# A change to a kernel

A Trainium2 kernel in raw Bass. Each change is traced through the code before it is run; then its result is given, and at the end why.

## The inputs

From the reference program:

~~~python
D_MODEL = 1024
BATCH = 1
SEQ = 256
DEPTH = 1
GRID_W = 64
HEAD_DIM = 64
N_HEADS_DIL = 8
N_HEADS_NA = 8
WIDTH_DIL = N_HEADS_DIL * HEAD_DIM
WIDTH_NA = N_HEADS_NA * HEAD_DIM
DIL_PATTERNS = ((128, 1), (512, 4), (2048, 16))
QUERY_BLOCK = 64
NA_ROWS_MAX = 8
NA_COLS = 16
T5_BUCKETS = 32
T5_MAX_DISTANCE = 1024
D_FF = 2816
CONV_WIDTH = 3
RMS_EPS = 1e-6
IN_SPLITS = (WIDTH_DIL, WIDTH_DIL, WIDTH_DIL, WIDTH_NA, WIDTH_NA, WIDTH_NA, D_MODEL, D_MODEL)
IN_COLS = sum(IN_SPLITS)
DEPTH_2 = 2
MOBA_HEADS = 8
MOBA_BLOCK = 256
MOBA_TOPK = 3
SB_HEADS = 8
MLA_HEADS = 8
MLA_Q_LORA = 256
MLA_KV_LORA = 128
MLA_NOPE = 64
MLA_ROPE = 32
MLA_V = 64
MLA_QK = MLA_NOPE + MLA_ROPE
ROPE_THETA = 500000.0
PARTIAL_ROT = HEAD_DIM // 4
Q_BLOCK = 128
N_BRANCH = 3
BRANCH_W = 512
N_SUB = 3
EPS = 1e-6
MOBA_W = MOBA_HEADS * HEAD_DIM
SB_W = SB_HEADS * HEAD_DIM
SPLIT_1 = 3 * MOBA_W
SPLIT_2 = SPLIT_1 + 3 * SB_W
SPLIT_3 = SPLIT_2 + MLA_Q_LORA
SPLIT_4 = SPLIT_3 + MLA_KV_LORA
def setup_inputs(seed=0):
    out = dict(first_inputs(seed))
    for name, value in second_inputs(seed + 1).items():
        if name != "x":
            out[name + "_2"] = value
    return out
def setup_inputs(seed=0):
    import zlib
    import numpy as np
    out = dict(_drawn_inputs(seed))
    spreads = {}
    factors = {'g_mix': 5.625, 'g_ffn': 3.05, 'conv_b': 5.983, 'mla_q_norm_2': 5.852}
    for name, (base, spread) in spreads.items():
        noise = np.random.default_rng([zlib.crc32(name.encode()), seed]).standard_normal(out[name].shape)
        drawn = base * np.exp(spread * noise) if base else spread * noise
        out[name] = __import__('jax').numpy.asarray(drawn.astype(out[name].dtype))
    for name, factor in factors.items():
        out[name] = (out[name] * factor).astype(out[name].dtype)
    return out
~~~

## The kernel

This version passes the check below. Parts that the changes do not touch are left out, as marked.

~~~python
from contextlib import ExitStack
import numpy as np
import concourse.bass as bass
from concourse import mybir
F32 = mybir.dt.float32
F32R = mybir.dt.float32r
ACT = mybir.ActivationFunctionType
ALU = mybir.AluOpType
P = 128
SEQ = 256
D = 1024
KT = D // P
HEADS = 8
HD = 64
D_FF = 2816
FT = D_FF // P
FD = FT // 2
GRID_W = 64
ROWS = SEQ // GRID_W
LAYERS = 2
# ... lines 21 to 25 left out
CH = 16 * P
RAW = 3
# ... lines 28 to 33 stand in the diff
              + [f"branch.{n}.{h}" for n in range(2) for h in range(2)])
MIX_HEAD = ["moba." + n for n in QKV[:4]]
# ... lines 36 to 49 left out
NAMES = chunk_names()
AT = {n: c for c, n in enumerate(NAMES)}
CHUNKS = len(NAMES)
# ... lines 53 to 68 left out
    at = [-1] * ADA_START
# ... lines 70 to 87 left out
    at, out = 0, {}
# ... lines 89 to 96 left out
CCOL, NCCOL = columns(("ident", P), ("ones", P), ("causal", TRI))
# ... lines 98 to 103 left out
        self.count, self.seen = 0, {}
    def up(self, *labels, n=1):
        self.count += n
        for label in labels:
            self.seen[label] = self.count
        return self.sem, n
    def at(self, label):
        return self.sem, (1 if self.known is None else self.known[label])
def program(nc, d, known):
    with ExitStack() as ctx:
        def sb(name, shape, dt=F32, scope=ctx):
            return scope.enter_context(nc.sbuf_tensor(name, shape, dt))
        raw = sb("raw", [P, RAW, CH])
        sb("weight_shift", [P, 56])
        hi = [sb(f"hi{i}", [P, CH], F32R) for i in range(SPLIT)]
        lo = [sb(f"lo{i}", [P, CH], F32R) for i in range(SPLIT)]
# ... lines 120 to 122 left out
        h_hi = sb("h_hi", [P, KT, SEQ], F32R)
        h_lo = sb("h_lo", [P, KT, SEQ], F32R)
        work_all = sb("work", [P, 4, 2 * SEQ])
        work = [work_all[:, i, :] for i in range(4)]
# ... lines 127 to 132 left out
        mod = ada_out
        gain = sb("gain", [P, 2 * 8 + LAYERS * 24])
        post_gain = sb("post_gain", [P, LAYERS * 24])
        half_b = sb("half_b", [P, LAYERS, 24])
        eps = sb("eps", [P, 1])
        total = sb("total", [P, 2, 2])
        total_of_half = sb("total_of_half", [P, 2])
        factor = sb("factor", [P, 2])
# ... lines 141 to 143 left out
        with ExitStack() as scope:
            act_hi = sb("act_hi", [P, FT, SEQ], F32R, scope)
            act_lo = sb("act_lo", [P, FT, SEQ], F32R, scope)
            flat_f = sb("flat_f", [P, KT, SEQ], F32, scope)
# ... lines 148 to 153 stand in the diff
            br_lo = sb("br_lo", [P, 12, SEQ], F32R, scope)
            gates_a = sb("gates_a", [P, 12, SEQ], F32, scope)
            with ExitStack() as inner:
                gates_b = sb("gates_b", [P, 8, SEQ], F32, inner)
            lat = sb("lat", [P, 4, SEQ], F32, scope)
            lat_sq = sb("lat_sq", [P, 3, SEQ], F32, scope)
# ... lines 160 to 165 stand in the diff
            obr_lo = sb("obr_lo", [P, 8, SEQ], F32R, scope)
            ogates = sb("ogates", [P, 16, SEQ], F32, scope)
            bcon = sb("bcon", [P, NBCOL], F32, scope)
            bias = [sb(f"bias{i}", [P, 2 * SEQ], F32, scope) for i in range(3)]
# ... lines 170 to 172 left out
        att = ctx.enter_context(nc.psum_tensor("att", [P, 4, 512], F32))
# ... lines 174 to 177 left out
        def signal(name):
            signals[name] = Signal(ctx.enter_context(nc.semaphore(name)), name, known)
            return signals[name]
        s_cond_in, s_x_in, s_par_in, s_con_in = signal("cond_in"), signal("x_in"), signal("par_in"), signal("con_in")
        s_bcon_in, s_lpar_in, s_dcon_in = signal("bcon_in"), signal("lpar_in"), signal("dcon_in")
        s_arrived = [signal(f"arrived{i}") for i in range(RAW)]
        s_ada_in = [signal(f"ada_in{i}") for i in range(ADA_START)]
        s_bias_in = [signal(f"bias_in{i}") for i in range(3)]
        s_row_out, s_row_in, s_last_in = signal("row_out"), signal("row_in"), signal("last_in")
        s_cond_b_in = signal("cond_b_in")
        s_out_stored = signal("out_stored")
        s_eps_made = signal("eps_made")
        s_mm, s_scored, s_turned, s_pv = signal("mm"), signal("scored"), signal("turned"), signal("pv")
# ... lines 191 to 196 stand in the diff
        s_lo, s_taken_v, s_ada_used, s_mods = signal("lo"), signal("taken_v"), signal("ada_used"), signal("mods")
# ... lines 198 to 204 stand in the diff
        ident = con[:, CCOL["ident"]]
        ones = con[:, CCOL["ones"]]
        def two(ap):
            return ap.rearrange("p (a t) -> p a t", a=2)
# ... lines 209 to 228 left out
        def by_token(ap):
            return ap.rearrange("p a t -> p (a t)").rearrange("p (u n) -> p u n", u=2)
        def row_of(tag):
            if tag == "out":
                return flat2(oa[:, 8:12, :])
            return flat2(ra[:, 0:4, :]) if tag[2:] == "post1" else ffn_row[:]
        turned_at = [pt[:], nps[:], att[:, 0, :], att[:, 1, :]]
        def turned_tile(t):
            return work[t // 2][:, t % 2 * SEQ:(t % 2 + 1) * SEQ]
        def across(t):
            return turned_at[t // 2][:, t % 2 * SEQ:(t % 2 + 1) * SEQ]
# ... lines 240 to 284 left out
        def _(eng):
# ... lines 286 to 306 left out
            eng.dma_start(cs[:], d["cond"][:, D:2 * D].to_broadcast([P, D])).then_inc(*s_cond_b_in.up(1, n=16))
            turned_row("down", mod[:, 40:48])
            eng.dma_start(last_row[:], d["g_final"].to_broadcast([P, D])).then_inc(*s_last_in.up("g", n=16))
# ... lines 310 to 313 left out
            eng.wait_ge(*s_last_in.at("g"))
            eng.wait_ge(*s_row_in.at("1.post2"))
        @block.tensor
        def _(eng):
            mm = nc.tensor.matmul
            def three(out, w_hi, w_lo, a_hi, a_lo, start, stop, skip=False):
                mm(out, w_hi, a_hi, start=start, stop=False, skip_group_check=skip)
                mm(out, w_hi, a_lo, start=False, stop=False, skip_group_check=skip)
                return mm(out, w_lo, a_hi, start=False, stop=stop, skip_group_check=skip)
            def free_bank(unit):
                if unit in BEFORE:
# ... lines 325 to 344 stand in the diff
                out = free_bank((c, 0))
                s = c % SPLIT
# ... lines 347 to 351 left out
                ins.then_inc(*s_mm.up((c, 0), c))
            def branch(name):
                l, _, n, half = name.split(".")
# ... lines 355 to 358 left out
                eng.wait_ge(*s_lo.at(c))
# ... lines 360 to 381 left out
            def latent_kv(name):
# ... lines 383 to 385 left out
                for part in range(4):
# ... lines 387 to 396 left out
                    ins.then_inc(*s_mm.up((c, part), *([c] if part == 3 else [])))
            def chunk(name):
# ... lines 399 to 405 left out
                elif name.split(".")[-1][0] == "v":
                    tm(name)
# ... lines 408 to 439 stand in the diff
                        eng.wait_ge(*s_h.at((l + ".merged", t // 2)))
                by_rows(l + ".out", 4, h_hi, h_lo, ready)
            def down(stage):
                def ready(t):
                    eng.wait_ge(*s_act.at((stage, t)))
                by_rows(stage, FD, act_hi, act_lo, ready)
# ... lines 446 to 463 stand in the diff
                    kind, h = heads[s]
                    if s >= 2:
# ... lines 466 to 572 left out
            def mixing(l, heads, slots, extra):
                n = len(heads)
                scored = []
                for s in range(max(n + 2, len(slots))):
# ... lines 577 to 584 left out
                    if s in extra:
                        extra[s]()
# ... lines 587 to 614 stand in the diff
                fm(f"{l}.moba.q1")
                mixing(l, MIX_HEADS, MIX_SLOTS, {
# ... lines 617 to 626 stand in the diff
            act = nc.scalar.activation
            def split(c):
                if c >= CHUNKS:
                    return
                eng.wait_ge(*s_arrived[c % RAW].at(c))
                if c >= SPLIT:
                    eng.wait_ge(*s_mm.at(c - SPLIT))
                act(hi[c % SPLIT][:], raw[:, c % RAW, :], ACT.Copy).then_inc(*s_hi.up(c))
            def log_exp():
                nc.scalar.preload_act_table_set("natural_log_exp_and_others")
            def root(tag, a, total_at, rest):
                nc.scalar.drain()
# ... lines 639 to 692 stand in the diff
                c = AT[name]
                bank = lin[:, BANK[(c, 0)], :]
                eng.wait_ge(*s_mm.at((c, 0)))
                if kind == "gate":
# ... lines 697 to 700 left out
                    else:
                        if k == 0:
                            eng.wait_ge(*s_halved.at(l))
                        for j in range(2):
                            ins = act(out[:, j, :], bank[:, j * SEQ:(j + 1) * SEQ],
                                      ACT.Identity if k < RAW_GATES else ACT.Tanh,
                                      bias=half_b[:, int(l), 2 * k + j:2 * k + j + 1], scale=0.5)
# ... lines 708 to 794 left out
            def silu_gate(stage, k):
                c = AT[f"{stage}.{k}"]
# ... lines 797 to 803 stand in the diff
            eng.dma_start(con[:], d["con"]).then_inc(*s_con_in.up("con", n=16))
# ... lines 805 to 807 left out
            eng.wait_ge(*s_eps_made.at("eps"))
            log_exp()
            for a in range(2):
                act(att[:, 2:4, :], two(x[:, a, :]), ACT.Square, accum_out=total[:, a, 0:1])
                root("norm1", a, 0, eps[:, 0:1])
                nc.scalar.drain()
                act(by_token(work_all)[:, a, :], x[:, a, :], ACT.Identity, scale=factor[:, a:a + 1]).then_inc(
# ... lines 815 to 819 left out
            for n in ("q0", "k0"):
                take(f"o.dil.{n}")
# ... lines 822 to 830 stand in the diff
                c = AT[f"o.up.{k}"]
                eng.wait_ge(*s_mm.at((c, 0)))
# ... lines 833 to 839 left out
                act(work[2 + k % 2][:, 0:SEQ], work[k % 2][:, SEQ:2 * SEQ], ACT.Gelu_apprx_tanh).then_inc(
                    *s_gated.up(("o.up", k)))
            eng.wait_ge(*s_cond_b_in.at(1))
# ... lines 843 to 851 stand in the diff
                    silu_gate(l + ".up0", k)
# ... lines 853 to 860 stand in the diff
                    take(f"{l}.moba.{n}")
                    split(AT[f"{l}.moba.{n}"] + SPLIT)
                def square_q():
                    nc.scalar.drain()
                    act(lat_sq[:, 0:2, :], lat[:, 0:2, :], ACT.Square).then_inc(
                        *s_squared.up((l + ".lat", 0)))
                def square_kv():
                    nc.scalar.drain()
                    act(lat_sq[:, 2, :], lat[:, 2, :], ACT.Square).then_inc(
                        *s_squared.up((l + ".lat", 1)))
                def latent_r():
# ... lines 872 to 874 left out
                    nc.scalar.drain()
                    act(rs[:], rs[:], ACT.Exp, scale=-0.5).then_inc(*s_r.up(l + ".lat"))
                def latent_first():
                    eng.wait_ge(*s_lat.at(l))
                    act(lat_hi, lat[:, 0:3, :], ACT.Copy).then_inc(*s_lat_hi.up(l))
                def tanh_of(k):
                    out = gate_tiles(l, 2 * k, 2)
                    nc.scalar.drain()
# ... lines 883 to 885 left out
                }, {
# ... lines 887 to 889 left out
                    17: [lambda: tanh_of(0)], 18: [lambda: tanh_of(1)], 19: [lambda: tanh_of(2)],
# ... lines 891 to 900 stand in the diff
                    silu_gate(l + ".up2", k)
# ... lines 902 to 908 stand in the diff
            tt, ts, stt = ve.tensor_tensor, ve.tensor_scalar, ve.scalar_tensor_tensor
            ada_done = []
            def split(c):
                if c >= CHUNKS:
                    return
# ... lines 914 to 919 stand in the diff
                ve.tensor_tensor_reduce(out=w, in0=w, in1=cs[:], scale=1.0, scalar=0.0,
                                        op0=ALU.mult, op1=ALU.add,
                                        accum_out=ada_out[:, h:h + 1]).then_inc(*s_ada_used.up(h))
# ... lines 923 to 927 left out
            def shift_and_gain(tag, a, b, g, out):
                assert a + 16 <= len(ada_done)
                ve.drain()
                tt(mod[:, a:a + 16], ada_out[:, a:a + 16], b, ALU.add)
                ve.drain()
                stt(out, mod[:, a + 8:a + 16], 1.0, g, ALU.add, ALU.mult).then_inc(*s_mods.up(tag))
                ve.drain()
# ... lines 935 to 939 left out
            def layer_post(l, s):
                a = ADA_ONCE + ADA_LAYER * int(l) + 24 * s + 16
                assert a + 8 <= len(ada_done)
                ve.drain()
                tt(mod[:, a:a + 8], ada_out[:, a:a + 8], lpar[:, int(l), 24 * s + 16:24 * s + 24], ALU.add)
                ve.drain()
# ... lines 946 to 948 left out
                ve.drain()
                ts(out, out, 1.0 if s == 1 else 0.5, None, ALU.mult).then_inc(*s_mods.up(f"row {l}.post{s}"))
            def gate_of(a, tag):
                assert a + 8 <= len(ada_done)
                ve.drain()
                tt(mod[:, a:a + 8], ada_out[:, a:a + 8], par[:, PCOL["b_ada"]][:, a:a + 8], ALU.add).then_inc(
                    *s_mods.up("row " + tag))
            def modulated(tag, g):
# ... lines 957 to 1021 stand in the diff
                if s >= 2:
                    eng.wait_ge(*s_turned.at((l, s - 2)))
                for t in range(2):
                    if kind in ("dil", "na"):
                        cols, add = slice(t * SEQ, (t + 1) * SEQ), bias[s % 3]
                    else:
                        cols, add = slice(t * P, (2 * t + 1) * P), con[:, CCOL["causal"]]
                    ins = ve.tensor_tensor_reduce(out=work[s % 2][:, cols], in0=att[:, s % 2, cols], in1=add[:, cols],
                                                  scale=1.0, scalar=3e38, op0=ALU.add, op1=ALU.min,
                                                  accum_out=mn[:, s % 2, t:t + 1])
# ... lines 1032 to 1200 left out
            ve.drain()
            mixing("o", ONCE_HEADS, "dil.v0", ONCE_SLOTS, {12: [lambda: gate_of(16, "out")]})
            shift_and_gain("o.1", 24, par[:, PCOL["b_ada"]][:, 24:40], par[:, PCOL["g_ffn"]], gain[:, 8:16])
# ... lines 1204 to 1234 stand in the diff
                for k in range(FT):
                    swiglu(l + ".up0", l + ".down0", k)
# ... lines 1237 to 1248 stand in the diff
                for i, name in enumerate(("q0", "k0", "v0")):
                    split(AT[f"{l}.moba.{name}"] + SPLIT)
# ... lines 1251 to 1253 left out
                mixing(l, MIX_HEADS, "moba.q1", MIX_SLOTS, {
                    0: [lambda: rotate_moba(l, "q1")], 1: [lambda: rotate_moba(l, "k1")], 8: [lambda: layer_post(l, 1)],
                    12: [lambda: latents(l), lambda: rotate_mla_k(l), lambda: latents_second(l)],
# ... lines 1257 to 1266 stand in the diff
                    swiglu(l + ".up2", l + ".down2", k)
# ... lines 1268 to 1280 stand in the diff
    f = np.float32
    t = np.arange(SEQ)
# ... lines 1283 to 1295 left out
    count = (np.abs(rel) <= 64) * 1 + (rel % 4 == 0) * 1 + (rel % 16 == 0) * 1
# ... lines 1297 to 1304 left out
        half = n_rot // 2
# ... lines 1306 to 1320 left out
    kk, n = w.shape
    return w.reshape(kk // P, P, n // P, P).transpose(2, 1, 0, 3)
def fm_chunks(w, order=None):
# ... lines 1324 to 1427 left out
~~~

## The check

Each version is built for the chip and then run in the instruction-level simulator with its race detector on. The run must end, and the outputs must be finite and agree with the reference within bounds. A version can fail by a data race, a semaphore race, a deadlock, NaN or inf, wrong values, a read of memory that it has not written, or a refusal by the build. The simulator fills memory that was never written with NaN and refuses most reads of bytes that still belong to an earlier tile.

## Change 1, to the kernel above

~~~diff
--- before.py
+++ after.py
@@ -28,6 +28,8 @@
 SPLIT = 3
 NADA = 3
 TRI = 3 * P
+HALF = CH // 2
+BR_SHIFT = 72
 QKV = ["q0", "k0", "v0", "q1", "k1", "v1"]
 ONCE_HEAD = ["dil." + n for n in QKV[:3]]
 ONCE_SLOTS = (["dil." + n for n in QKV[3:]] + ["na." + n for n in QKV] + [f"gate.{k}" for k in range(8)]
@@ -148,6 +150,7 @@
             ffn_row = sb("ffn_row", [P, D], F32, scope)
             last_row = sb("last_row", [P, D], F32, scope)
         with ExitStack() as scope:
+            sb("br_shift", [P, BR_SHIFT], F32, scope)
             ra = sb("ra", [P, 15, SEQ], F32, scope)
             rb = sb("rb", [P, 12, SEQ], F32, scope)
             br_hi = sb("br_hi", [P, 12, SEQ], F32R, scope)
@@ -160,6 +163,7 @@
             turn = sb("turn", [P, 2, SEQ], F32, scope)
             rs, lat_hi, lat_lo = turn, br_hi[:, 8:11, :], br_lo[:, 8:11, :]
         with ExitStack() as scope:
+            sb("obr_shift", [P, BR_SHIFT], F32, scope)
             oa = sb("oa", [P, 12, SEQ], F32, scope)
             ob = sb("ob", [P, 12, SEQ], F32, scope)
             obr_hi = sb("obr_hi", [P, 8, SEQ], F32R, scope)
@@ -191,6 +195,7 @@
         s_summed, s_rotated, s_across = signal("summed"), signal("rotated"), signal("across")
         s_hi, s_taken_a, s_silu = signal("hi"), signal("taken_a"), signal("silu")
         s_squared, s_r, s_h_hi, s_part_a = signal("squared"), signal("r"), signal("h_hi"), signal("part_a")
+        s_whole = signal("whole")
         s_exped, s_pt_copied, s_logged, s_w = signal("exped"), signal("pt_copied"), signal("logged"), signal("w")
         s_o_hi, s_gated, s_conved, s_lat_hi = signal("o_hi"), signal("gated"), signal("conved"), signal("lat_hi")
         s_tanh, s_merged_hi = signal("tanh"), signal("merged_hi")
@@ -198,7 +203,7 @@
         s_maxed, s_normed, s_o_taken, s_sp, s_d = (signal("maxed"), signal("normed"), signal("o_taken"),
                                                    signal("sp"), signal("d"))
         s_part_v, s_h, s_x = signal("part_v"), signal("h"), signal("x_made")
-        s_z, s_scaled = signal("z"), signal("scaled")
+        s_scaled, s_h_hi_v = signal("scaled"), signal("h_hi_v")
         s_act, s_taps, s_merged, s_rot, s_lat = (signal("act_made"), signal("taps"), signal("merged"), signal("rot"),
                                                  signal("lat_made"))
         s_lat_lo, s_halved = signal("lat_lo"), signal("halved")
@@ -325,20 +330,43 @@
                     before = BEFORE[unit]
                     eng.wait_ge(*(s_taken_v if taken_by_vector(before) else s_taken_a).at(before))
                 return lin[:, BANK[unit], :]
-            def fm(name, tag=None):
+            def fm(name):
                 c = AT[name]
                 eng.wait_ge(*s_lo.at(c))
                 out = free_bank((c, 0))
                 s = c % SPLIT
-                order = ([(j, t) for j in range(2) for t in range(KT)] if tag is None else
-                         [(j, t) for t in range(KT) for j in range(2)])
-                for j, t in order:
-                    if tag is not None and j == 0:
-                        eng.wait_ge(*s_h.at((tag, t)))
-                    b = slice((j * KT + t) * P, (j * KT + t + 1) * P)
-                    ins = three(out[:, j * SEQ:(j + 1) * SEQ], hi[s][:, b], lo[s][:, b], h_hi[:, t, :], h_lo[:, t, :],
-                                t == 0 and (tag is None or j == 0), t == KT - 1, skip=tag is not None)
+                for j in range(2):
+                    for t in range(KT):
+                        b = slice((j * KT + t) * P, (j * KT + t + 1) * P)
+                        ins = three(out[:, j * SEQ:(j + 1) * SEQ], hi[s][:, b], lo[s][:, b], h_hi[:, t, :],
+                                    h_lo[:, t, :], t == 0, t == KT - 1)
                 ins.then_inc(*s_mm.up((c, 0), c))
+            def fm_first(tag, *names):
+                outs = []
+                for i, name in enumerate(names):
+                    c = AT[name]
+                    eng.wait_ge(*s_lo.at(c))
+                    out = free_bank((c, 0))
+                    outs.append(out)
+                    for t in (0, 2, 1, 3, 4, 5, 6, 7):
+                        if i == 0:
+                            eng.wait_ge(*(s_h_hi_v if t in (2, 3) else s_h_hi).at((tag, t)))
+                        for j in range(2):
+                            b = slice((j * KT + t) * P, (j * KT + t + 1) * P)
+                            o = out[:, j * SEQ:(j + 1) * SEQ]
+                            mm(o, hi[c % SPLIT][:, b], h_hi[:, t, :], start=t == 0 and j == 0, stop=False,
+                               skip_group_check=True)
+                            mm(o, lo[c % SPLIT][:, b], h_hi[:, t, :], start=False, stop=False, skip_group_check=True)
+                for i, name in enumerate(names):
+                    c = AT[name]
+                    for t in (4, 5, 6, 7, 0, 1, 2, 3):
+                        if i == 0:
+                            eng.wait_ge(*s_h.at((tag, t)))
+                        for j in range(2):
+                            b = slice((j * KT + t) * P, (j * KT + t + 1) * P)
+                            ins = mm(outs[i][:, j * SEQ:(j + 1) * SEQ], hi[c % SPLIT][:, b], h_lo[:, t, :], start=False,
+                                     stop=t == 3, skip_group_check=True)
+                    ins.then_inc(*s_mm.up((c, 0), c))
             def tm(name):
                 c = AT[name]
                 eng.wait_ge(*s_lo.at(c))
@@ -408,32 +436,35 @@
                 else:
                     fm(name)
             def by_rows(stage, count, a_hi, a_lo, ready):
-                for k in range(count):
+                def one(k, kk, a):
+                    t = 2 * k + kk
+                    s = AT[f"{stage}.{k}"] % SPLIT
+                    tokens = slice(a * P, (a + 1) * P)
+                    for i, (act, w) in enumerate(((a_hi, hi), (a_hi, lo), (a_lo, hi))):
+                        for n in range(2):
+                            ins = mm(att[:, 2 * a + n, :], act[:, t, tokens],
+                                     w[s][:, kk * D + n * 512:kk * D + (n + 1) * 512], start=t == 0 and i == 0,
+                                     stop=t == 2 * count - 1 and i == 2)
+                    return ins
+                for k in range(count - 2):
                     c = AT[f"{stage}.{k}"]
                     eng.wait_ge(*s_lo.at(c))
-                    s = c % SPLIT
-                    def one(kk, a):
-                        t = 2 * k + kk
-                        tokens = slice(a * P, (a + 1) * P)
-                        for i, (act, w) in enumerate(((a_hi, hi), (a_hi, lo), (a_lo, hi))):
-                            for n in range(2):
-                                ins = mm(att[:, 2 * a + n, :], act[:, t, tokens],
-                                         w[s][:, kk * D + n * 512:kk * D + (n + 1) * 512], start=t == 0 and i == 0,
-                                         stop=t == 2 * count - 1 and i == 2)
-                        return ins
-                    if k < count - 1:
+                    for kk in range(2):
+                        ready(2 * k + kk)
+                        for a in range(2):
+                            ins = one(k, kk, a)
+                    ins.then_inc(*s_mm.up(c))
+                for a in range(2):
+                    for k in (count - 2, count - 1):
+                        c = AT[f"{stage}.{k}"]
                         for kk in range(2):
-                            ready(2 * k + kk)
-                            for a in range(2):
-                                ins = one(kk, a)
-                        ins.then_inc(*s_mm.up(c))
-                    else:
-                        ready(2 * k)
-                        ready(2 * k + 1)
-                        for a in range(2):
-                            for kk in range(2):
-                                ins = one(kk, a)
-                            ins.then_inc(*s_mm.up((stage, a), *([c] if a else [])))
+                            if a == 0:
+                                eng.wait_ge(*s_lo.at(c))
+                                ready(2 * k + kk)
+                            ins = one(k, kk, a)
+                        if a == 1 and k == count - 2:
+                            ins.then_inc(*s_mm.up(c))
+                    ins.then_inc(*s_mm.up((stage, a), *([c] if a else [])))
             def out_proj(l):
                 def ready(t):
                     if t % 2 == 0:
@@ -446,18 +477,22 @@
             def keep_busy(n):
                 for _ in range(n):
                     mm(lin[:, 0, 0:SEQ], ones, con[:, 0:SEQ], start=True, stop=True)
-            def turn_tokens(tag, buf):
-                for a in range(2):
-                    for t in range(KT):
-                        if a == 0 and t == 0:
-                            eng.wait_ge(*(s_part_a if tag == "norm1" else s_part_v).at((tag, 0)))
-                        if a == 1 and t % 2 == 0:
-                            by = s_part_a if tag == "norm1" or t in (0, 4) else s_part_v
-                            eng.wait_ge(*by.at((tag, 1, t // 2)))
-                        ins = nc.tensor.transpose(across(t)[:, a * P:(a + 1) * P], by_token(buf)[:, a, t * P:(t + 1) * P],
-                                                  ident)
-                        if a and t % 2:
-                            ins.then_inc(*s_across.up((tag, t // 2)))
+            def turn_tokens(tag, buf, a):
+                for t in range(KT):
+                    if a == 0 and t == 0:
+                        eng.wait_ge(*(s_part_a if tag == "norm1" else s_part_v).at((tag, 0)))
+                    if a == 1 and t % 2 == 0:
+                        by = s_part_a if tag == "norm1" or t in (0, 4) else s_part_v
+                        eng.wait_ge(*by.at((tag, 1, t // 2)))
+                    ins = nc.tensor.transpose(across(t)[:, a * P:(a + 1) * P], by_token(buf)[:, a, t * P:(t + 1) * P],
+                                              ident)
+                    if a and t % 2:
+                        ins.then_inc(*s_across.up((tag, t // 2)))
+            def into_h(tag, buf, n, m):
+                keep_busy(n)
+                turn_tokens(tag, buf, 0)
+                keep_busy(m)
+                turn_tokens(tag, buf, 1)
             def scores(l, heads, *steps):
                 products = []
                 for s in steps:
@@ -587,28 +622,26 @@
                     if s < len(slots):
                         chunk(f"{l}.{slots[s]}")
             eng.wait_ge(*s_con_in.at("con"))
-            turn_tokens("norm1", work_all)
-            fm("o.dil.q0", "norm1")
+            into_h("norm1", work_all, 0, 0)
+            fm_first("norm1", "o.dil.q0")
             fm("o.dil.k0")
             tm("o.dil.v0")
             mixing("o", ONCE_HEADS, ONCE_SLOTS, {})
             out_proj("o")
-            keep_busy(8)
-            turn_tokens("norm2", oa[:, 0:8, :])
-            for k in range(FT):
-                fm(f"o.up.{k}", "norm2" if k == 0 else None)
+            into_h("norm2", oa[:, 0:8, :], 5, 4)
+            fm_first("norm2", "o.up.0", "o.up.1")
+            for k in range(2, FT):
+                fm(f"o.up.{k}")
             down("o.down")
             eng.wait_ge(*s_dcon_in.at("dcon"))
             for l in map(str, range(LAYERS)):
-                keep_busy(14 if l == "0" else 8)
-                turn_tokens(l + ".pre0", flat_f)
-                for k in range(FT):
-                    fm(f"{l}.up0.{k}", l + ".pre0" if k == 0 else None)
+                into_h(l + ".pre0", flat_f, 8 if l == "0" else 5, 8 if l == "0" else 4)
+                fm_first(l + ".pre0", f"{l}.up0.0", f"{l}.up0.1")
+                for k in range(2, FT):
+                    fm(f"{l}.up0.{k}")
                 down(l + ".down0")
-                keep_busy(8)
-                turn_tokens(l + ".pre1", flat_f)
-                fm(f"{l}.moba.q0", l + ".pre1")
-                fm(f"{l}.moba.k0")
+                into_h(l + ".pre1", flat_f, 5, 4)
+                fm_first(l + ".pre1", f"{l}.moba.q0", f"{l}.moba.k0")
                 rotary_moba(l, "q0")
                 tm(f"{l}.moba.v0")
                 rotary_moba(l, "k0")
@@ -617,10 +650,10 @@
                     0: lambda: rotary_moba(l, "q1"), 1: lambda: rotary_moba(l, "k1"), 11: lambda: latent_sums(l),
                     12: lambda: rotary_mla(l, "k"), 14: lambda: rotary_mla(l, "q")})
                 out_proj(l)
-                keep_busy(8)
-                turn_tokens(l + ".pre2", rb[:, 0:8, :])
-                for k in range(FT):
-                    fm(f"{l}.up2.{k}", l + ".pre2" if k == 0 else None)
+                into_h(l + ".pre2", rb[:, 0:8, :], 5, 4)
+                fm_first(l + ".pre2", f"{l}.up2.0", f"{l}.up2.1")
+                for k in range(2, FT):
+                    fm(f"{l}.up2.{k}")
                 down(l + ".down2")
         @block.scalar
         def _(eng):
@@ -639,54 +672,68 @@
                 act(factor[:, a:a + 1], total[:, a, total_at:total_at + 1], ACT.Ln, bias=rest, scale=1.0 / D)
                 nc.scalar.drain()
                 act(factor[:, a:a + 1], factor[:, a:a + 1], ACT.Exp, scale=-0.5).then_inc(*s_r.up((tag, a)))
-            def half_done(a):
-                nc.scalar.drain()
-                act(total_of_half[:, a:a + 1], total[:, a, 0:1], ACT.Identity, bias=eps[:, 0:1], scale=1.0 / D)
-            def norm_of_x(tag, by):
-                eng.wait_ge(*s_x.at((by, 0)))
-                act(two(by_token(work_all)[:, 0, :]), two(x[:, 0, :]), ACT.Square, accum_out=total[:, 0, 0:1])
-                root(tag, 0, 0, eps[:, 0:1])
+            def split_half(c, part):
+                if c >= CHUNKS:
+                    return
+                if part == 0:
+                    eng.wait_ge(*s_arrived[c % RAW].at(c))
+                    eng.wait_ge(*s_mm.at(c - SPLIT))
+                cols = slice(part * HALF, (part + 1) * HALF)
+                act(hi[c % SPLIT][:, cols], raw[:, c % RAW, cols], ACT.Copy).then_inc(
+                    *s_hi.up(c if part else (c, 0)))
+            def factor_of_result(tag, banks, a):
+                eng.wait_ge(*s_mm.at((banks, a)))
+                act(two(by_token(work_all)[:, a, :]), att[:, 2 * a:2 * a + 2, :], ACT.Square,
+                    accum_out=total[:, a, 0:1])
+                root(tag, a, 0, eps[:, 0:1])
+            def factor_of_x(tag, by, a):
+                if a == 0:
+                    eng.wait_ge(*s_x.at((by, 0)))
+                    act(two(by_token(work_all)[:, 0, :]), two(x[:, 0, :]), ACT.Square, accum_out=total[:, 0, 0:1])
+                    root(tag, 0, 0, eps[:, 0:1])
+                    return
                 for half in range(2):
                     eng.wait_ge(*s_x.at((by, 1, half)))
                     act(work[2 + half], x[:, 1, half * 512:(half + 1) * 512], ACT.Square,
                         accum_out=total[:, 1, half:half + 1])
                     if half == 0:
-                        half_done(1)
+                        nc.scalar.drain()
+                        act(total_of_half[:, 1:2], total[:, 1, 0:1], ACT.Identity, bias=eps[:, 0:1], scale=1.0 / D)
                 root(tag, 1, 1, total_of_half[:, 1:2])
-            def post_norm(tag, banks):
-                for a in range(2):
-                    eng.wait_ge(*s_mm.at((banks, a)))
-                    act(work[2 * a], att[:, 2 * a, :], ACT.Square, accum_out=total[:, a, 0:1]).then_inc(
-                        *s_squared.up((tag, a)))
-                    half_done(a)
-                    eng.wait_ge(*s_z.at((tag, a)))
-                    act(work[2 * a + 1], att[:, 2 * a + 1, :], ACT.Square, accum_out=total[:, a, 1:2])
-                    root(tag, a, 1, total_of_half[:, a:a + 1])
-            def pre_norm(tag, by, buf):
-                norm_of_x(tag, by)
+            def scaled_quarters(tag, buf):
                 nc.scalar.drain()
                 for q in (0, 2):
                     part = slice(q * SEQ, (q + 1) * SEQ)
                     act(by_token(buf)[:, 1, part], x[:, 1, part], ACT.Identity, scale=factor[:, 1:2]).then_inc(
                         *s_part_a.up((tag, 1, q)))
+            def norms(post, banks, pre, buf, c):
+                normed = post[1] == "."
+                if normed:
+                    factor_of_result(post, banks, 0)
+                split_half(c, 0)
+                factor_of_x(pre, post, 0)
+                if normed:
+                    factor_of_result(post, banks, 1)
+                split_half(c, 1)
+                factor_of_x(pre, post, 1)
+                scaled_quarters(pre, buf)
             def h_first(tag, shift, mods, g):
                 eng.wait_ge(*s_mods.at(mods))
-                def whole(t):
+                def from_x(out, t):
                     eng.wait_ge(*s_across.at((tag, t // 2)))
-                    act(turned_tile(t), across(t), ACT.Identity, bias=mod[:, shift + t:shift + t + 1],
-                        scale=gain[:, g + t:g + t + 1])
-                def first(t):
-                    if t // 2 % 2 == 0:
+                    return act(out, across(t), ACT.Identity, bias=mod[:, shift + t:shift + t + 1],
+                               scale=gain[:, g + t:g + t + 1])
+                for t in (0, 1):
+                    from_x(h_hi[:, t, :], t).then_inc(*s_h_hi.up((tag, t)))
+                for t in (6, 7):
+                    from_x(turned_tile(t), t)
+                nc.scalar.drain()
+                for t in (4, 5, 6, 7):
+                    if t < 6:
                         eng.wait_ge(*s_scaled.at((tag, t)))
                     act(h_hi[:, t, :], turned_tile(t), ACT.Copy).then_inc(*s_h_hi.up((tag, t)))
-                for t in (0, 4):
-                    whole(t + 2)
-                    first(t)
-                    first(t + 1)
-                    whole(t + 3)
-                    nc.scalar.drain()
-                    first(t + 2)
-                    first(t + 3)
+                for t in (0, 1, 2, 3):
+                    from_x(turned_tile(t), t).then_inc(*s_whole.up((tag, t)))
             def take(name):
                 l, kind = name.split(".")[:2]
                 what = name.split(".")[-1]
@@ -797,7 +844,7 @@
                 eng.wait_ge(*s_mm.at((c, 0)))
                 act(work[2 + k % 2][:, 0:SEQ], lin[:, BANK[(c, 0)], 0:SEQ], ACT.Silu).then_inc(*s_gated.up((stage, k)))
             def down(stage):
-                for k in range(FD - 1):
+                for k in range(FD - 2):
                     split(AT[f"{stage}.{k}"] + SPLIT)
             eng.dma_start(x[:], d["x"]).then_inc(*s_x_in.up("x", n=16))
             eng.dma_start(par[:], d["par"]).then_inc(*s_par_in.up("par", n=16))
@@ -822,9 +869,9 @@
                 split(AT[f"o.dil.{n}"] + SPLIT)
             mixing("o", ONCE_HEADS, "dil.v0", ONCE_SLOTS, {}, {})
             log_exp()
-            for k in range(3):
+            for k in range(2):
                 split(AT[f"o.out.{k}"] + SPLIT)
-            pre_norm("norm2", "out", oa[:, 0:8, :])
+            norms("out", "o.out", "norm2", oa[:, 0:8, :], AT["o.up.1"])
             h_first("norm2", 24, "o.1", 8)
             split(AT["o.out.3"] + SPLIT)
             for k in range(FT):
@@ -843,9 +890,15 @@
             act(cs[:], cs[:], ACT.Silu).then_inc(*s_silu.up(1))
             log_exp()
             down("o.down")
-            norm_of_x("norm3", "down")
+            c = AT["0.up0.1"]
+            factor_of_x("norm3", "down", 0)
+            split_half(c, 0)
+            split_half(c, 1)
+            factor_of_x("0.pre0", "norm3", 0)
+            factor_of_x("norm3", "down", 1)
+            factor_of_x("0.pre0", "norm3", 1)
+            scaled_quarters("0.pre0", flat_f)
             for l in map(str, range(LAYERS)):
-                pre_norm(l + ".pre0", "norm3" if l == "0" else "0.post2", flat_f)
                 h_first(l + ".pre0", ADA_ONCE + ADA_LAYER * int(l), l + ".0", 16 + 24 * int(l))
                 split((AT["0.up0.0"] if l == "0" else AT["1.up0.0"]) - 1 + SPLIT)
                 for k in range(FT):
@@ -853,8 +906,7 @@
                     split(AT[f"{l}.up0.{k}"] + SPLIT)
                 log_exp()
                 down(l + ".down0")
-                post_norm(l + ".post0", l + ".down0")
-                pre_norm(l + ".pre1", l + ".post0", flat_f)
+                norms(l + ".post0", l + ".down0", l + ".pre1", flat_f, AT[f"{l}.moba.k0"])
                 h_first(l + ".pre1", ADA_ONCE + ADA_LAYER * int(l) + 24, l + ".1", 16 + 24 * int(l) + 8)
                 split(AT[f"{l}.down0.10"] + SPLIT)
                 for n in ("q0", "k0", "v0"):
@@ -891,10 +943,9 @@
                     20: [lambda: tanh_of(3)]})
                 tag = l + ".post1"
                 log_exp()
-                for k in range(3):
+                for k in range(2):
                     split(AT[f"{l}.out.{k}"] + SPLIT)
-                post_norm(tag, l + ".out")
-                pre_norm(l + ".pre2", tag, rb[:, 0:8, :])
+                norms(tag, l + ".out", l + ".pre2", rb[:, 0:8, :], AT[f"{l}.up2.1"])
                 h_first(l + ".pre2", ADA_ONCE + ADA_LAYER * int(l) + 48, l + ".2", 16 + 24 * int(l) + 16)
                 split(AT[f"{l}.out.3"] + SPLIT)
                 for k in range(FT):
@@ -902,7 +953,11 @@
                     split(AT[f"{l}.up2.{k}"] + SPLIT)
                 log_exp()
                 down(l + ".down2")
-                post_norm(l + ".post2", l + ".down2")
+                if l == "0":
+                    norms("0.post2", "0.down2", "1.pre0", flat_f, AT["1.up0.1"])
+                else:
+                    for a in range(2):
+                        factor_of_result("1.post2", "1.down2", a)
         @block.vector
         def _(eng):
             ve = nc.vector
@@ -914,6 +969,13 @@
                 eng.wait_ge(*s_hi.at(c))
                 tt(lo[c % SPLIT][:], raw[:, c % RAW, :], hi[c % SPLIT][:].bitcast(F32), ALU.subtract).then_inc(
                     *s_lo.up(c))
+            def split_half(c, part):
+                if c >= CHUNKS:
+                    return
+                eng.wait_ge(*s_hi.at(c if part else (c, 0)))
+                cols = slice(part * HALF, (part + 1) * HALF)
+                tt(lo[c % SPLIT][:, cols], raw[:, c % RAW, cols], hi[c % SPLIT][:, cols].bitcast(F32),
+                   ALU.subtract).then_inc(*s_lo.up(c if part else (c, 0)))
             def ada_one(h):
                 eng.wait_ge(*s_ada_in[ada_slot(h)].at(h))
                 w = ada_buffer(h)
@@ -957,65 +1019,66 @@
                 shift = {"norm1": 0, "norm2": 24}.get(tag)
                 if shift is None:
                     shift = ADA_ONCE + ADA_LAYER * int(tag[0]) + 24 * int(tag[-1])
-                def whole(t):
+                def from_x(out, t):
                     eng.wait_ge(*s_across.at((tag, t // 2)))
-                    ts(turned_tile(t), across(t), gain[:, g + t:g + t + 1], mod[:, shift + t:shift + t + 1],
-                       ALU.mult, ALU.add).then_inc(*s_scaled.up((tag, t)))
-                def rest(t):
-                    eng.wait_ge(*s_h_hi.at((tag, t)))
+                    return ts(out, across(t), gain[:, g + t:g + t + 1], mod[:, shift + t:shift + t + 1],
+                              ALU.mult, ALU.add)
+                for t in (2, 3):
+                    from_x(h_hi[:, t, :], t).then_inc(*s_h_hi_v.up((tag, t)))
+                for t in (4, 5):
+                    from_x(turned_tile(t), t).then_inc(*s_scaled.up((tag, t)))
+                for t in (4, 5, 6, 7, 0, 1, 2, 3):
+                    if t in (0, 1, 2, 3):
+                        eng.wait_ge(*s_whole.at((tag, t)))
+                    else:
+                        eng.wait_ge(*s_h_hi.at((tag, t)))
                     tt(h_lo[:, t, :], turned_tile(t), h_hi[:, t, :].bitcast(F32), ALU.subtract).then_inc(
                         *s_h.up((tag, t)))
-                whole(0)
-                whole(1)
-                rest(0)
-                rest(1)
-                whole(4)
-                whole(5)
-                for t in range(2, KT):
-                    rest(t)
-            def rest_of_stage(tag, banks, buf, normed):
+            def times(tag, banks, buf, a, n):
+                part = slice(n * 512, (n + 1) * 512)
+                eng.wait_ge(*s_mm.at((banks, a)))
+                tt(by_token(buf)[:, a, part], att[:, 2 * a + n, :], row_of(tag)[:, part], ALU.mult)
+            def plus(tag, buf, a, normed):
+                ve.drain()
+                if normed:
+                    eng.wait_ge(*s_r.at((tag, a)))
+                for half in range(1 + a):
+                    part = slice(half * 512, half * 512 + D // (1 + a))
+                    if normed:
+                        ins = stt(x[:, a, part], by_token(buf)[:, a, part], factor[:, a:a + 1], x[:, a, part], ALU.mult,
+                                  ALU.add)
+                    else:
+                        ins = tt(x[:, a, part], x[:, a, part], by_token(buf)[:, a, part], ALU.add)
+                    ins.then_inc(*s_x.up((tag, a, half) if a else (tag, a)))
+            def rest_of_stage(tag, banks, buf, c):
+                normed = tag[1] == "."
+                eng.wait_ge(*s_row_in.at(tag))
+                times(tag, banks, buf, 0, 1)
+                times(tag, banks, buf, 0, 0)
+                plus(tag, buf, 0, normed)
+                split_half(c, 0)
+                times(tag, banks, buf, 1, 1)
+                times(tag, banks, buf, 1, 0)
+            def scaled_x(tag, buf, a):
                 buf = by_token(buf)
-                def times(a, n):
-                    part = slice(n * 512, (n + 1) * 512)
-                    if normed and n == 0:
-                        eng.wait_ge(*s_squared.at((tag, a)))
-                    else:
-                        eng.wait_ge(*s_mm.at((banks, a)))
-                    ins = tt(buf[:, a, part], att[:, 2 * a + n, :], row_of(tag)[:, part], ALU.mult)
-                    if normed and n:
-                        ins.then_inc(*s_z.up((tag, a)))
-                def plus(a):
-                    ve.drain()
-                    if normed:
-                        eng.wait_ge(*s_r.at((tag, a)))
-                    for half in range(1 + a):
-                        part = slice(half * 512, half * 512 + D // (1 + a))
-                        if normed:
-                            ins = stt(x[:, a, part], buf[:, a, part], factor[:, a:a + 1], x[:, a, part], ALU.mult, ALU.add)
-                        else:
-                            ins = tt(x[:, a, part], x[:, a, part], buf[:, a, part], ALU.add)
-                        ins.then_inc(*s_x.up((tag, a, half) if a else (tag, a)))
-                eng.wait_ge(*s_row_in.at(tag))
-                times(0, 1)
-                times(0, 0)
-                if normed:
-                    times(1, 1)
-                    plus(0)
-                    times(1, 0)
-                else:
-                    plus(0)
-                    times(1, 1)
-                    times(1, 0)
-                plus(1)
-            def scaled_x(tag, buf):
-                buf = by_token(buf)
-                eng.wait_ge(*s_r.at((tag, 0)))
-                ts(buf[:, 0, :], x[:, 0, :], factor[:, 0:1], None, ALU.mult).then_inc(*s_part_v.up((tag, 0)))
-                eng.wait_ge(*s_r.at((tag, 1)))
+                eng.wait_ge(*s_r.at((tag, a)))
+                if a == 0:
+                    ts(buf[:, 0, :], x[:, 0, :], factor[:, 0:1], None, ALU.mult).then_inc(*s_part_v.up((tag, 0)))
+                    return
                 for q in (1, 3):
                     part = slice(q * SEQ, (q + 1) * SEQ)
                     ts(buf[:, 1, part], x[:, 1, part], factor[:, 1:2], None, ALU.mult).then_inc(
                         *s_part_v.up((tag, 1, q)))
+            def into_norm(post, banks, pre, buf, c):
+                rest_of_stage(post, banks, buf, c)
+                if post[1] == ".":
+                    scaled_x(pre, buf, 0)
+                    plus(post, buf, 1, True)
+                else:
+                    plus(post, buf, 1, False)
+                    scaled_x(pre, buf, 0)
+                split_half(c, 1)
+                scaled_x(pre, buf, 1)
             def largest(l, heads, s):
                 kind, h = heads[s]
                 eng.wait_ge(*s_scored.at((l, s)))
@@ -1204,31 +1267,43 @@
             eng.wait_ge(*s_lpar_in.at("lpar"))
             ts(half_b[:], lpar[:, :, LCOL["b_gate"]], 0.5, None, ALU.mult).then_inc(*s_halved.up("0", "1"))
             for k in range(3):
-                split(AT[f"o.out.{k}"] + SPLIT)
+                if k < 2:
+                    split(AT[f"o.out.{k}"] + SPLIT)
                 ada(AT[f"o.out.{k}"])
-            rest_of_stage("out", "o.out", oa[:, 0:8, :], False)
-            scaled_x("norm2", oa[:, 0:8, :])
+            into_norm("out", "o.out", "norm2", oa[:, 0:8, :], AT["o.up.1"])
             modulated("norm2", 8)
             split(AT["o.out.3"] + SPLIT)
             for k in range(FT):
                 conv_glu(k)
             gate_of(40, "down")
             for k in range(FD - 1):
-                c = AT[f"o.down.{k}"] + SPLIT
-                split(c)
+                if k < FD - 2:
+                    split(AT[f"o.down.{k}"] + SPLIT)
                 if k == 0:
                     eng.wait_ge(*s_silu.at(1))
                 ada(AT[f"o.down.{k}"])
             layer_gain("0", 0)
-            rest_of_stage("down", "o.down", flat_f, False)
-            eng.wait_ge(*s_last_in.at("g"))
-            for a in range(2):
+            c = AT["0.up0.1"]
+            def final_norm(a):
                 eng.wait_ge(*s_r.at(("norm3", a)))
                 for half in range(1 + a):
                     part = slice(half * 512, half * 512 + D // (1 + a))
                     stt(x[:, a, part], x[:, a, part], factor[:, a:a + 1], last_row[:, part], ALU.mult, ALU.mult).then_inc(
                         *s_x.up(("norm3", a, half) if a else ("norm3", a)))
-            scaled_x("0.pre0", flat_f)
+            eng.wait_ge(*s_last_in.at("g"))
+            eng.wait_ge(*s_row_in.at("down"))
+            times("down", "o.down", flat_f, 0, 1)
+            times("down", "o.down", flat_f, 0, 0)
+            plus("down", flat_f, 0, False)
+            final_norm(0)
+            times("down", "o.down", flat_f, 1, 1)
+            times("down", "o.down", flat_f, 1, 0)
+            plus("down", flat_f, 1, False)
+            split_half(c, 0)
+            scaled_x("0.pre0", flat_f, 0)
+            final_norm(1)
+            split_half(c, 1)
+            scaled_x("0.pre0", flat_f, 1)
             for l in map(str, range(LAYERS)):
                 modulated(l + ".pre0", 16 + 24 * int(l))
                 split(AT[f"{l}.up0.0"] - 1 + SPLIT)
@@ -1237,12 +1312,12 @@
                 layer_post(l, 0)
                 for k in range(FD - 1):
                     c = AT[f"{l}.down0.{k}"]
-                    split(c + SPLIT)
+                    if k < FD - 2:
+                        split(c + SPLIT)
                     ada(c)
                     if k == 4:
                         layer_gain(l, 1)
-                rest_of_stage(l + ".post0", l + ".down0", flat_f, True)
-                scaled_x(l + ".pre1", flat_f)
+                into_norm(l + ".post0", l + ".down0", l + ".pre1", flat_f, AT[f"{l}.moba.k0"])
                 modulated(l + ".pre1", 16 + 24 * int(l) + 8)
                 split(AT[f"{l}.down0.10"] + SPLIT)
                 eng.wait_ge(*s_dcon_in.at("dcon"))
@@ -1257,10 +1332,10 @@
                     14: [lambda: rotate_mla_q(l)]})
                 layer_gain(l, 2)
                 for k in range(3):
-                    split(AT[f"{l}.out.{k}"] + SPLIT)
+                    if k < 2:
+                        split(AT[f"{l}.out.{k}"] + SPLIT)
                     ada(AT[f"{l}.out.{k}"])
-                rest_of_stage(l + ".post1", l + ".out", rb[:, 0:8, :], True)
-                scaled_x(l + ".pre2", rb[:, 0:8, :])
+                into_norm(l + ".post1", l + ".out", l + ".pre2", rb[:, 0:8, :], AT[f"{l}.up2.1"])
                 modulated(l + ".pre2", 16 + 24 * int(l) + 16)
                 split(AT[f"{l}.out.3"] + SPLIT)
                 for k in range(FT):
@@ -1268,13 +1343,16 @@
                 layer_post(l, 2)
                 for k in range(FD - 1):
                     c = AT[f"{l}.down2.{k}"]
-                    split(c + SPLIT)
+                    if k < FD - 2:
+                        split(c + SPLIT)
                     ada(c)
                     if l == "0" and k == 4:
                         layer_gain("1", 0)
-                rest_of_stage(l + ".post2", l + ".down2", flat_f, True)
                 if l == "0":
-                    scaled_x("1.pre0", flat_f)
+                    into_norm("0.post2", "0.down2", "1.pre0", flat_f, AT["1.up0.1"])
+                else:
+                    rest_of_stage("1.post2", "1.down2", flat_f, CHUNKS)
+                    plus("1.post2", flat_f, 1, True)
             assert len(ada_done) == ADA_ALL
     return {n: s.seen for n, s in signals.items()}
 def constants():
~~~

### Trace

1. Hunks in order.
- Constants: `HALF` = 1024 columns, `BR_SHIFT` = 72.
- `br_shift`, `obr_shift`: unused padding of 288 bytes per partition, moving `ra`/`oa` and what follows.
- Semaphores: `whole` and `h_hi_v` added, `z` removed.
- TensorE `fm` loses its tag. New `fm_first` works on two `lin` banks and waits on `s_h_hi`, `s_h_hi_v`, `s_h`.
- `by_rows`: the last two chunks run half `a` = 0 first, then `a` = 1.
- `turn_tokens` per half; `into_h` puts `keep_busy` (`lin[:, 0]`) between the halves.
- ScalarE: `split_half`, `factor_of_result` (reads `att[:, 2a:2a+2]`), `factor_of_x`, `norms`, new `h_first`, one whole `split` fewer per stage.
- VectorE: `split_half`, new `modulated`, `times`, `plus`, `into_norm`, `final_norm`. The waits on `s_squared` and the `s_z` increments are gone.

2. `fm_first` flags. For each name, `start=t == 0 and j == 0` is true only for the first matmul into the bank. The Trainium skill, page "PSUM — Partial Sum Buffer", states that this clears the written-bits of the whole bank, so the first write of j = 1 overwrites and later ones add. Does the second name clear the first name's bits? Only if `BANK` gives both the same bank, and `BANK` is left out. With disjoint columns and one start per bank, the three products hi·hi, lo·hi and hi·lo are all summed.

3. Is the second chunk split in time for `fm_first`? Take `o.out.k` at index b+k, which gives `o.up.1` = b+5 if `o.up.0` follows `o.out.3`.
- The old loop split b+3, b+4, b+5. The new loop splits b+3 and b+4, and b+5 comes through `split_half`.
- `split_half(c, 0)` waits `s_mm.at(c - SPLIT)`, that is chunk b+2 = `count - 2`. It is raised at `a == 1 and k == count - 2`, after the last read of that slot.
- TensorE reaches that point without waiting on b+5, so no cycle forms there.
- `s_lo.at(c)` is raised at part 1, and both engines issue part 1 before the normalisation that `into_h` needs.

4. `s_mm` increments in the new `by_rows` tail with count = 4.
- a = 0: k = 2, then k = 3, then `up((stage, 0))`.
- a = 1: k = 2 gives `up(b+2)`, k = 3 gives `up((stage, 1), b+3)`.

Each increment sits on a different matmul. After `(stage, 0)` TensorE writes only `att[:, 2]` and `att[:, 3]`, so readers of banks 0 and 1 are clear of it.

5. Who reads `att` after a normed stage? Take the first one, `norms("0.post0", "0.down0", ...)`, where `post[1] == "."` is true. `att` is `[P, 4, 512]` fp32, so each `att[:, i, :]` is one 2 KiB bank on all 128 partitions.
- ScalarE `factor_of_result(post, banks, 0)`: `eng.wait_ge(*s_mm.at((banks, a)))`, then one `act(..., att[:, 2 * a:2 * a + 2, :], ACT.Square, ...)`. This reads banks 0 and 1.
- VectorE `rest_of_stage`: wait `s_row_in`, then `times(tag, banks, buf, 0, 1)` with `eng.wait_ge(*s_mm.at((banks, a)))` reads `att[:, 1, :]`. Then `times(..., 0, 0)` reads `att[:, 0, :]`.

6. Is anything left that keeps the two engines apart on those banks? The removed code did. ScalarE read bank 2a while VectorE read bank 2a+1. ScalarE then waited `s_z.at((tag, a))` before bank 2a+1, and VectorE waited `s_squared.at((tag, a))` before bank 2a.
- Both waits are gone. The first cross wait on VectorE is `s_r.at((tag, a))` in `plus`, which comes after both `times`.
- The first cross wait on ScalarE is `s_x.at((by, 0))` in `factor_of_x`, which comes after the Square.
- Both engines are released by the same `s_mm` value and read banks 0 and 1 with no order between them.

The same PSUM page states that two engines on one bank and quadrant at once raise `PSUM_COLLISION`, ScalarE-read against VectorE-read included, and that colliding readers mostly get wrong data. This is a bank conflict at `0.post0`, a = 0.

7. Half a = 1. ScalarE `factor_of_result(post, banks, 1)` follows `root(pre, 0)`. VectorE `times(.., 1, 1)` and `times(.., 1, 0)` follow `split_half(c, 0)`, whose wait on `s_hi.at((c, 0))` covers only an earlier ScalarE instruction. Banks 2 and 3 are therefore also read unordered by both engines. This repeats at `1.post0`, at `post1` and `post2` of both layers, and for `1.post2` through the final `factor_of_result` loop. The stages `"out"` and `"down"` have `post[1]` = "u" and "o", so only VectorE reads `att` there.

8. `h_first` against `modulated` on the `across` banks: `pt` holds t 0,1; `nps` holds 2,3; `att0` holds 4,5; `att1` holds 6,7.
- ScalarE reads `pt`, then `att1`, and at the end `pt` and `nps`. VectorE reads `nps`, then `att0`.
- Is ScalarE's late read of `nps` ordered after VectorE's? ScalarE waits `s_scaled.at((tag, 4))` first, and that is raised on a VectorE instruction issued after the two `nps` reads on its strict FIFO queue. That wait closes it.
- `h_lo` for t 0..3 waits `s_whole`. For t 2,3 it reads `h_hi` written by VectorE itself; the `s_whole` it waits for is raised by ScalarE after its wait on `s_scaled.at((tag, 4))`, which a VectorE instruction issued after those writes raises. For t 4..7 it waits `s_h_hi`.

9. `factor[:, a]` reuse in `norms`.
- `root(pre, 0)` rewrites `factor[:, 0]` after `s_x.at((post, 0))`, which is raised by the `stt` that read it.
- `root(pre, 1)` follows `s_x.at((post, 1, 1))`, raised by the last reader of `factor[:, 1]`.
- `scaled_x(pre, buf, 0)` waits `s_r.at((pre, 0))`, and column 0 is not rewritten before the next stage.
- In the `norm3` block, `final_norm(a)` waits `s_r("norm3", a)` and the next `root` waits `s_x("norm3", ...)`.

10. Deadlock in the `norm3` block.
- ScalarE order: x(down,0), hi halves, x(norm3,0), x(down,1,·), x(norm3,1,·).
- VectorE order: plus 0, r(norm3,0), mm(o.down,1), plus 1, hi(c,0), r(pre0,0), r(norm3,1), hi(c), r(pre0,1).

Each wait is met by an instruction that is not behind it, so the chain runs through.

11. Do the transposes into `att0` and `att1` (a = 0, t 4..7) overwrite banks still being read? They wait `s_part_v.at((tag, 0))` from `scaled_x(pre, buf, 0)`. That comes after all four `times` on VectorE and after `s_r(pre, 0)`, which ScalarE raises after its bank 0-1 Square. ScalarE's bank 2-3 Square may still be running, on banks the transposes do not touch. `keep_busy` on `lin[:, 0]` between the halves has `start=True` and lies before `fm_first`.

12. SBUF grows by 288 bytes in two scopes. The total cannot be formed because allocations are left out.

13. Weighing. Flags, split order, `factor` reuse and the wait graph close on printed lines. The unordered ScalarE and VectorE reads of `att` banks 0 and 1 in steps 5 and 6 have no closing line, and both start from one semaphore value. The stage `0.post0` meets this first. The forecast is a PSUM bank conflict reported as a data race. The remaining doubt is whether the detector counts a read against a read, on which the Trainium skill does not say.

Verdict before the run: it fails with a data race (chance of passing: 42 in 100).

### Result

The version failed with a data race.

~~~text
PsumBankConflict: PSUM bank conflict (core 0): Activation READ(att) and the earlier DVE READ(att) both use PSUM bank 2, partitions 0-31, and nothing orders them: the earlier instruction is DVE instruction #728 and engine Activation is only synchronized with DVE instructions through #723.
Prior Instruction I-17513 : DVE TensorTensor wait:S[mm]>=99 out=[dt.float32@flat_f_set:[[2048, 128], [1, 512]]] in=[dt.float32@att_set:[[2048, 128], [1, 512]], dt.float32@ffn_row_set:[[1024, 128], [1, 512]]] op=AluOpType.mult 
Current Instruction I-14814 : ACT Activation wait:S[mm]>=99 out=[dt.float32@work_set:[[2048, 128], [1, 1024]], dt.float32@total_set:[[4, 128], [1, 1]]] in=[dt.float32@att_set:[[2048, 128], [1, 1024]], 0, 1, 0] func=ActivationFunctionType.Square 
~~~

## Why change 1 failed

Another version passed the same check. Against the failing version (the hunks that bear on the fault; 2 others are left out):

~~~diff
--- before.py
+++ after.py
@@ -203,7 +203,7 @@
         s_maxed, s_normed, s_o_taken, s_sp, s_d = (signal("maxed"), signal("normed"), signal("o_taken"),
                                                    signal("sp"), signal("d"))
         s_part_v, s_h, s_x = signal("part_v"), signal("h"), signal("x_made")
-        s_scaled, s_h_hi_v = signal("scaled"), signal("h_hi_v")
+        s_z, s_scaled, s_h_hi_v = signal("z"), signal("scaled"), signal("h_hi_v")
         s_act, s_taps, s_merged, s_rot, s_lat = (signal("act_made"), signal("taps"), signal("merged"), signal("rot"),
                                                  signal("lat_made"))
         s_lat_lo, s_halved = signal("lat_lo"), signal("halved")
@@ -681,11 +681,17 @@
                 cols = slice(part * HALF, (part + 1) * HALF)
                 act(hi[c % SPLIT][:, cols], raw[:, c % RAW, cols], ACT.Copy).then_inc(
                     *s_hi.up(c if part else (c, 0)))
+            def half_done(a):
+                nc.scalar.drain()
+                act(total_of_half[:, a:a + 1], total[:, a, 0:1], ACT.Identity, bias=eps[:, 0:1], scale=1.0 / D)
             def factor_of_result(tag, banks, a):
                 eng.wait_ge(*s_mm.at((banks, a)))
-                act(two(by_token(work_all)[:, a, :]), att[:, 2 * a:2 * a + 2, :], ACT.Square,
-                    accum_out=total[:, a, 0:1])
-                root(tag, a, 0, eps[:, 0:1])
+                act(work[2 * a], att[:, 2 * a, :], ACT.Square, accum_out=total[:, a, 0:1]).then_inc(
+                    *s_squared.up((tag, a)))
+                half_done(a)
+                eng.wait_ge(*s_z.at((tag, a)))
+                act(work[2 * a + 1], att[:, 2 * a + 1, :], ACT.Square, accum_out=total[:, a, 1:2])
+                root(tag, a, 1, total_of_half[:, a:a + 1])
             def factor_of_x(tag, by, a):
                 if a == 0:
                     eng.wait_ge(*s_x.at((by, 0)))
@@ -1036,8 +1043,14 @@
                         *s_h.up((tag, t)))
             def times(tag, banks, buf, a, n):
                 part = slice(n * 512, (n + 1) * 512)
-                eng.wait_ge(*s_mm.at((banks, a)))
-                tt(by_token(buf)[:, a, part], att[:, 2 * a + n, :], row_of(tag)[:, part], ALU.mult)
+                normed = tag[1] == "."
+                if normed and n == 0:
+                    eng.wait_ge(*s_squared.at((tag, a)))
+                else:
+                    eng.wait_ge(*s_mm.at((banks, a)))
+                ins = tt(by_token(buf)[:, a, part], att[:, 2 * a + n, :], row_of(tag)[:, part], ALU.mult)
+                if normed and n:
+                    ins.then_inc(*s_z.up((tag, a)))
             def plus(tag, buf, a, normed):
                 ve.drain()
                 if normed:
~~~

Change 1 merged the two ScalarE Squares into one read of `att[:, 2 * a:2 * a + 2, :]` and removed the `s_squared` and `s_z` waits. Those waits kept ScalarE and VectorE on different banks in the original kernel.

In the message both instructions wait only on `S[mm]>=99`. I-17513 is a `times` into `flat_f` with `ffn_row`, 512 columns of `att`. I-14814 is the 1024-column Square of `factor_of_result`. ScalarE has seen VectorE only through #723, so #728 is unordered against it.

The stage is likely `0.post0`, the first normed one. The message names neither `a` nor `n`. Its "bank 2" need not be `att[:, 2]`, since the PSUM allocations are partly left out.

The rule is in the message and agrees with the Trainium skill, page "PSUM — Partial Sum Buffer": two engines on one bank and quadrant at once collide, reads against reads included. A chip would be harmed when the reads overlap: `PSUM_COLLISION`, and mostly wrong data.

The repair cures the fault. ScalarE reads bank `2 * a` while VectorE reads `2 * a + 1`. Then `s_z.at((tag, a))` and `s_squared.at((tag, a))`, each raised by the reading instruction itself, let the engines swap banks.

The trace in hindsight. Step 6 decided it: both cross waits gone, both engines released by one `s_mm` value.

Step 13 left open whether the detector counts a read against a read. The PSUM page counts reads against reads as a collision on the chip, as step 6 itself cited, but does not speak of the checker; the message shows that the checker counts them too.

Step 7 named the same fault for `a` = 1. The passing version lacks it, since the restored waits are per `(tag, a)`. The message does not say which half was reported.

Step 2 rested on the left-out `BANK`, step 3 on an assumed chunk order, so step 13 is false in saying that flags and split order close on printed lines. Step 3 is also too broad in "before the normalisation that `into_h` needs": `factor_of_x(pre, post, 0)` and `scaled_x(pre, buf, 0)` come before part 1, and only the second half's normalisation comes after it. Step 8 closed the `nps` read by VectorE queue order; the printed hunks of the repair leave those lines alone and that version passed, but two hunks are not shown.

To carry over. When a change removes cross-engine waits around a PSUM tensor or widens one engine's read over more banks, list per bank which engines read it and find the semaphore between each pair. A shared wait on the matmul's semaphore orders neither reader against the other.
